# A change to a kernel

A Trainium2 kernel in raw Bass. Each change is traced through the code before it is run; then its result is given, and at the end why.

## The inputs

From the reference program:

~~~python
D_MODEL = 1024
BATCH = 1
SEQ = 256
DEPTH = 1
CONV_WIDTH = 512
CONV_K = 31
HGRN_HEADS = 4
HGRN_DK = 128
HGRN_DV = 128
HGRN_KW = HGRN_HEADS * HGRN_DK
HGRN_VW = HGRN_HEADS * HGRN_DV
CHUNK = 64
MEM_LEN = 256
XA_HEADS = 4
XA_HEAD_DIM = D_MODEL // XA_HEADS
N_GROUPS = 4
EXPERTS_PER_GROUP = 8
N_EXPERTS = N_GROUPS * EXPERTS_PER_GROUP
TOP_K = 2
D_FF = 512
EPS = 1e-6
ROUTER_BIAS_SCALE = 0.01
_COLS = (CONV_WIDTH, CONV_WIDTH, HGRN_KW, HGRN_KW, HGRN_VW, HGRN_VW, D_MODEL, D_MODEL)
IN_COLS = sum(_COLS)
SPLITS = [sum(_COLS[:i]) for i in range(1, len(_COLS))]
DEPTH_2 = 2
GRID_W = 64
CTX_LEN = 256
HEAD_DIM = 64
NA_HEADS = D_MODEL // 2 // HEAD_DIM
NA_WIN_ROWS = 8
NA_WIN_COLS = 16
DIFF_HEAD_DIM = 64
DIFF_V_DIM = 2 * DIFF_HEAD_DIM
DIFF_HEADS = D_MODEL // 2 // DIFF_V_DIM
NA_WIDTH = NA_HEADS * HEAD_DIM
DIFF_QK_WIDTH = DIFF_HEADS * 2 * DIFF_HEAD_DIM
DIFF_V_WIDTH = DIFF_HEADS * DIFF_V_DIM
ATTN_OUT_WIDTH = NA_WIDTH + DIFF_V_WIDTH
CONV_WIDTH_2 = 3
def setup_inputs(seed=0):
    out = dict(first_inputs(seed))
    for name, value in second_inputs(seed + 1).items():
        if name != "x":
            out[name + "_2"] = value
    return out
def setup_inputs(seed=0):
    import zlib
    import numpy as np
    out = dict(_drawn_inputs(seed))
    spreads = {}
    factors = {'norm_mix_g': 2.85,
     'conv_ln_b': 13.709,
     'hgrn_onorm_g': 5.743,
     'norm_xa_g': 8.0,
     'norm_mem_g': 3.864,
     'router_group_b': 64.0,
     'router_expert_b': 21.376,
     'na_rpb_2': 4.899,
     'conv_b': 8.0,
     'conv_ln_g': 8.0,
     'norm_ffn_g': 8.0}
    for name, (base, spread) in spreads.items():
        noise = np.random.default_rng([zlib.crc32(name.encode()), seed]).standard_normal(out[name].shape)
        drawn = base * np.exp(spread * noise) if base else spread * noise
        out[name] = jnp.asarray(drawn.astype(out[name].dtype))
    for name, factor in factors.items():
        out[name] = (out[name] * factor).astype(out[name].dtype)
    return out
~~~

## The kernel

This version passes the check below. Parts that the changes do not touch are left out, as marked.

~~~python
from contextlib import ExitStack
import concourse.bass as bass
from concourse import mybir
F32 = mybir.dt.float32
U32 = mybir.dt.uint32
I32 = mybir.dt.int32
F32R = mybir.dt.float32r
ALU = mybir.AluOpType
ACT = mybir.ActivationFunctionType
AX = mybir.AxisListType
P = 128
T = 256
TT = T // P
D = 1024
KC = D // P
# ... lines 16 to 31 left out
NMOD = 9
NAH, HD = 8, 64
DH = 4
GRID = 64
KEYS = 2 * T
EPS = 1e-6
# ... lines 38 to 86 left out
def program(nc, x_in, mem, norm_mix_g, w_in, conv_w, conv_b, conv_ln_g, conv_ln_b, conv_w_out, hgrn_lb_logits,
# ... lines 88 to 93 left out
    with ctx:
        def sb(name, shape, dt=F32):
            return ctx.enter_context(nc.sbuf_tensor(name, shape, dt))
        def sem(name):
            return ctx.enter_context(nc.semaphore(name))
# ... lines 99 to 128 left out
        means = sb("means", [P, 2, P])
        tmp = sb("tmp", [P, 512])
        eps = sb("eps", [P, 1])
# ... lines 132 to 139 left out
        mod = sb("mod", [P, 2, NMOD, 2, KC])
        mod_scale = sb("mod_scale", [P, 8, KC])
        silu_c = sb("silu_c", [P, KC, 32 + 2 * BATCH - 2])
        small = sb("small", [P, 96])
# ... lines 144 to 150 left out
        lo = ctx.enter_context(nc.psum_tensor("lo", [P, 4, 512], F32))
        hi = ctx.enter_context(nc.psum_tensor("hi", [P, 4, 512], F32))
        ident, flip8, rot = mats[:, 0, :], mats[:, 1, :], mats[:, 2, :]
        def part(at, *shape):
            n = 1
            for s in shape:
                n *= s
            v = scratch[:, at:at + n]
            if len(shape) == 1:
                return v
            if len(shape) == 2:
                return v.rearrange("p (a b) -> p a b", a=shape[0])
            return v.rearrange("p (a b c) -> p a b c", a=shape[0], b=shape[1])
# ... lines 164 to 170 left out
        unit_loaded = [sem(f"unit_loaded{s}") for s in range(RING)]
        unit_used = [sem(f"unit_used{s}") for s in range(RING)]
        x_loaded, mem_loaded, ctx_loaded = sem("x_loaded"), sem("mem_loaded"), sem("ctx_loaded")
        mats_loaded, rows_loaded, consts_loaded, bias_loaded = (sem(n + "_loaded") for n in ("mats", "rows", "consts", "bias"))
        gain_loaded, out_stored = sem("gain_loaded"), sem("out_stored")
        dve_chain, act_chain = sem("dve_chain"), sem("act_chain")
        set_up = sem("set_up")
        cols_turned, cols_ready = sem("cols_turned"), sem("cols_ready")
        col_math = sem("col_math")
        norm_sq, norm_std, norm_xn = sem("norm_sq"), sem("norm_std"), sem("norm_xn")
        norm_turned, norm_ready = sem("norm_turned"), sem("norm_ready")
        x_ready = sem("x_ready")
# ... lines 183 to 299 left out
        cg_sig, upad, acc = part(0, CC, T), part(1024, CC, 286), part(2168, CC, T)
        qT, kT, cum = part(3192, CC, T), part(4216, CC, T), part(5240, CC, T)
        eb = [part(6264, CC, T), part(0, CC, T)]
        qk = [part(7288, CC, T), part(1024, CC, T)]
        grT = part(8312, CC, T)
        vtok = side[:, 1, 0:TT * CW].rearrange("p (t n) -> p t n", t=TT)
        gcT, grT2 = part(9336, KC, T), part(11384, KC, T)
        ST = ht[:, 0:CC, 0:T].rearrange("p h (t s) -> p h t s", t=TT)
        S01 = ht[:, CC:CC + 2, 0:T].rearrange("p a (b s) -> p a b s", b=2)
        oN = part(4216, CC, T)
        reset = gate_b[:]
        merged = side[:, 1, :].rearrange("p (c t) -> p c t", c=KC)
        LEVELS = 7
        xq, xk, xv = part(4096, KC, T), part(6144, KC, T), part(0, TT, D)
# ... lines 314 to 319 stand in the diff
        place, chosen, count = part(4608, TT, EXPERTS + 2), part(4736, TT, EXPERTS), part(4800, TT, EXPERTS)
        before_me, numbers = part(13440, P), part(13440 + P, PLACES)
        key, rank, spill, in_order = (part(4352 + EXPERTS * k, EXPERTS) for k in range(4))
        place_by, comb_by, tallied = part(4480, TT, EXPERTS), part(4544, TT, EXPERTS), part(3840, EXPERTS)
        above, taken, masked = part(8192, EXPERTS, EXPERTS), part(9216, EXPERTS, EXPERTS), part(10240, EXPERTS, EXPERTS)
        dn_w, dn_x = part(5120, UNIT), part(9216, KC, T)
        dn_sg, dn_h = part(11264, 4, T), part(12288, 4, T)
# ... lines 327 to 330 left out
        mrow = [(part(13440 + P + PLACES, 2 * T), tmp[:])[turn_of(m) % 2 if m < MOD_LEVELS else m % 2] for m in range(VECTORS)]
        mrow[16] = part(12288, 2 * T)
# ... lines 333 to 336 left out
        qe, qo, kaT, va = part(0, CC, T), part(1024, CC, T), part(2048, CC, KEYS), part(6144, 4, CW)
# ... lines 338 to 340 left out
        ap_, apt = part(12288, 4, KEYS), htpart(3072, 4, T)
        rawq, rtmp = part(12288, CC, T), part(13312, CC, T)
        dO, dsq = (unit_of(U_ATT + 5)[:, 2048 + 1024 * a:3072 + 1024 * a].rearrange("p (h n) -> p h n", h=CC) for a in range(2))
        bias = side[:, :, :].rearrange("p a (h n) -> p (a h) n", n=T)
# ... lines 345 to 348 left out
        xw = part(8192, KC, 2 * T)
        def att_weights(q):
# ... lines 351 to 354 left out
            home = gate_r[:] if q % 3 == 0 else side_r[:, 0, (q - 1) * D:q * D] if q < 3 else hi_r[:, (q % 3 - 1) * D:q % 3 * D]
            return w, home.rearrange("p (k n) -> p k n", k=2 if by_rows else KC), rest
        xT = x[:, :, :].rearrange("p t d -> p (t d)").rearrange("p (c t) -> p c t", c=KC)
# ... lines 358 to 360 left out
        mix_u = sem("mix_u")
        mix_cg, mix_q, mix_f, mix_v, mix_g, mix_gate = (sem("mix_" + n) for n in ("cg", "q", "f", "v", "g", "gate"))
        mix_fk, mix_ln_f, mix_scan, conv_step = (sem(n) for n in ("mix_fk", "mix_ln_f", "mix_scan", "conv_step"))
        rope_loaded = sem("rope_loaded")
        lev_diff, lev_exp, lev_qk, lev_s, lev_kept = (sem("lev_" + n) for n in ("diff", "exp", "qk", "s", "kept"))
        rms_sq, rms_ms, rms_std = (sem("rms_" + n) for n in ("sq", "ms", "std"))
        fm_turned, fm_copied, mix_mm, mix_math, cn_act = (sem(n) for n in ("fm_turned", "fm_copied", "mix_mm", "mix_math", "cn_act"))
        xa_q, xa_k, xa_v, xa_v1 = (sem("xa_" + n) for n in ("q", "k", "v", "v1"))
        sc_s, sc_nm, sc_e, sc_p, sc_t, sc_pt, sc_pv, sc_o = (sem("sc_" + n) for n in ("s", "nm", "e", "p", "t", "pt", "pv", "o"))
        rt_mm, rt_comb, rt_flag, act_in, act_out = (sem(n) for n in ("rt_mm", "rt_comb", "rt_flag", "act_in", "act_out"))
        ex_onehot, ex_weighted, ex_gathered, ex_hg, ex_sgd, ex_hd, ex_turned, ex_hTd, ex_back_turned, ex_back, ex_yd, ex_done = (
            sem("ex_" + n) for n in ("onehot", "weighted", "gathered", "hg", "sg", "h", "turned", "hT", "back_turned", "back", "y", "done"))
        dn_loaded, dn_gu, dn_sgd, dn_hd, dn_down, dn_added = (sem("dn_" + n) for n in ("loaded", "gu", "sg", "h", "down", "added"))
        moe_done, ex_wcol, ex_ylo = sem("moe_done"), sem("ex_wcol"), sem("ex_ylo")
        ex_order = sem("ex_order")
        wcol = small[:, 84:85]
        md_copied, md_turned, md_cols, md_scales = (sem("md_" + n) for n in ("copied", "turned", "cols", "scales"))
# ... lines 378 to 384 stand in the diff
        at_copied, at_rot, at_math = (sem("at_" + n) for n in ("copied", "rot", "math"))
        at_whi, at_wlo, at_wdone, at_xlo, at_half, at_rope, at_mhi, at_mlo = (
            sem("at_" + n) for n in ("whi", "wlo", "wdone", "xlo", "half", "rope", "mhi", "mlo"))
        na_bias = sem("na_bias")
        df_o, df_n = sem("df_o"), sem("df_n")
        cm_half, cm_out, cm_u, cm_tap, cm_v = (sem("cm_" + n) for n in ("half", "out", "u", "tap", "v"))
        def expert_of(w, at, order="e (p k) n -> p (e k) n"):
            return w[0, at].rearrange(order, p=P)
        @block.sync
        def _(sp):
            sp.dma_start(x[:], x_in[0].rearrange("(t p) d -> p t d", p=P)).then_inc(x_loaded, 16)
            for at, v in ((R_C, c_2), (R_MIX, norm_mix_g), (R_XA, norm_xa_g), (R_MEM, norm_mem_g), (R_FFN, norm_ffn_g),
                          (R_CONVB, conv_b), (R_LNG, conv_ln_g), (R_LNB, conv_ln_b)):
                s = v.rearrange("a (c p) -> (a c) p", p=P)
                sp.dma_start(rows[at:at + s.shape[0], 0, :], s).then_inc(rows_loaded, 16)
            sp.dma_start(rows[R_CCTX:R_END, 0, :], c_ctx_2.rearrange("(c p) -> c p", p=P)).then_inc(rows_loaded, 16)
            def load(n, halves):
                if n >= RING:
                    sp.wait_ge(unit_used[n % RING], n // RING)
                for dst, src in halves():
                    sp.dma_start(dst, src).then_inc(unit_loaded[n % RING], 16)
# ... lines 406 to 411 left out
            def mod_units(m):
                for j in range(2):
                    half = mod_w_2[m // NMOD][D // 2 * j:D // 2 * j + D // 2, D * (m % NMOD):D * (m % NMOD) + D]
# ... lines 415 to 501 left out
        def _(pool):
            pool.wait_ge(rows_loaded, 16 * 17)
            for dst, src in ((masks, k_masks), (desc[:, 0:PER_GROUP + 4 * BATCH], k_desc), (moe_gain, norm_ffn_g[0].rearrange("(p c) -> p c", p=P)), (scratch[:, 13440:13440 + P + PLACES], k_rank)):
                pool.dma_start(dst, src).then_inc(consts_loaded, 16)
# ... lines 506 to 515 left out
            for dst, src in ((cos, k_rope[:, 0, :]), (sin, k_rope[:, 1, :])):
                pool.dma_start(dst, src).then_inc(rope_loaded, 16)
            pool.wait_ge(ex_turned, EX_TURNS)
            for dst, src in ((window, k_window), (lam_in, diff_lambda_2[0].partition_broadcast(P))):
                pool.dma_start(dst, src).then_inc(rope_loaded, 16)
            pool.wait_ge(at_wdone, 3)
            pool.wait_ge(at_xlo, 2 * KC)
            for t in range(TT):
                for r in range(2):
                    for a in range(T // GRID):
                        src = bass.AP(rpb_pad.tensor, (7 + a - 2 * t - r) * P, [[1, GRID], [15 * P, NAH], [1, GRID]])
                        pool.dma_start(bias[GRID * r:GRID * r + GRID, t::2, GRID * a:GRID * a + GRID], src).then_inc(bias_loaded, 16)
# ... lines 528 to 530 left out
        def _(act):
# ... lines 532 to 534 left out
            def norm_stats(r, src, turned=0, ready=None, squares=xn, halves=range(TT)):
                if 0 in halves:
                    link(act.activation(small[:, 82:83], eps[:], ACT.Sqrt))
                if turned:
                    act.wait_ge(norm_turned, turned)
                for t in halves:
                    if ready:
                        act.wait_ge(ready[0], TT * ready[1] - TT + t + 1)
                    act.activation(squares[:, t, :], src[:, t, :], ACT.Square, accum_out=ss[:, t:t + 1]).then_inc(norm_sq, 1)
                    act.wait_ge(norm_sq, TT * r + t + 1)
                    act.activation(std[:, t:t + 1], ss[:, t:t + 1], ACT.Sqrt, bias=eps[:], scale=1.0 / D).then_inc(norm_std, 1)
            def norm_out(i, off, scale, shift=None):
                for c in range(4, KC):
                    act.wait_ge(norm_turned, 4 * i + c // 2 + 1)
                    act.activation(ht[:, c, off:off + T] if off is not None else merged[:, c, :], hi[:, c // 2, (c % 2) * T:(c % 2 + 1) * T], ACT.Identity,
                                   scale=scale[:, c:c + 1], bias=shift[:, c:c + 1] if shift is not None else 0.0
                                   ).then_inc(norm_ready, 1)
            act.dma_start(mats[:], k_mats).then_inc(mats_loaded, 16)
            for at, v in ((R_LB, hgrn_lb_logits), (R_ONORM, hgrn_onorm_g), (R_SUBLN, diff_subln_g_2)):
                s = v.rearrange("a (c p) -> (a c) p", p=P)
                act.dma_start(rows[at:at + s.shape[0], 0, :], s).then_inc(rows_loaded, 16)
            act.dma_start(rows[R_NG2:R_C, 0, :], norm_g_2.rearrange("l j (c p) -> (l j c) p", p=P)).then_inc(rows_loaded, 16)
            act.dma_start(rows[0:R2_END, 1, :], conv_w[0].rearrange("j (c p) -> (j c) p", p=P)).then_inc(rows_loaded, 16)
# ... lines 558 to 564 stand in the diff
            act.activation(silu_c[:, :, 2 * BATCH - 2], col(R_C, KC), ACT.Silu).then_inc(col_math, 1)
            act.activation(silu_c[:, :, 2 * BATCH - 1], col(R_CCTX, KC), ACT.Silu).then_inc(col_math, 1)
            act.activation(lbc[:, 0, :], small[:, 0:CC], ACT.Sigmoid).then_inc(col_math, 1)
            norm_out(0, 0, col(R_MIX, KC))
# ... lines 569 to 571 left out
            def mod_cols(m):
                act.wait_ge(md_turned, turn_of(m) + 1)
                at = 2 * KC * first_of(m)
                act.activation(mod[:].rearrange("p l m v c -> p (l m v c)")[:, at:2 * KC * (m + 1)], tbank[m][:, 0:2 * KC * (m + 1) - at], ACT.Copy).then_inc(md_cols, 1)
            for j in range(10):
                if j in (1, 2, 3, 5):
                    src, dst, fun, done = {1: (lo[:, 2:4, :], cg_sig, ACT.Sigmoid, mix_cg), 2: (lo[:, 0:2, :], qT, ACT.Silu, mix_q),
                                           3: (lo[:, 2:4, :], cum, ACT.Sigmoid, mix_f), 5: (lo[:, 2:4, :], grT, ACT.Silu, mix_g)}[j]
                    wait_used(act, u_in(j))
                    act.activation(dst, src, fun).then_inc(done, 1)
# ... lines 582 to 605 left out
            act.activation(eb[1][:, 0, :], hi[:, 1, 0:T], ACT.Sqrt, bias=eps[:], scale=1.0).then_inc(rms_std, 1)
            act.wait_ge(mix_math, 2)
            for c in range(CC):
                act.activation(acc[:, c, :], acc[:, c, :], ACT.Silu, scale=col(R_LNG + c), bias=col(R_LNB + c)).then_inc(cn_act, 1)
# ... lines 610 to 613 left out
            act.activation(eb[0], eb[0], ACT.Exp, scale=-0.5).then_inc(rms_std, 1)
# ... lines 615 to 664 left out
            for h in range(XH):
                act.wait_ge(sc_nm, h + 1)
                for t in range(TT):
                    act.activation(xp[:, h, t, :], hi[:, h, t * T:t * T + T], ACT.Exp, scale=XD ** -0.5,
                                   bias=small[:, 16 + 2 * h + t:17 + 2 * h + t],
                                   accum_out=small[:, 24 + 2 * h + t:25 + 2 * h + t]).then_inc(sc_e, 1)
# ... lines 671 to 686 left out
            act.activation(rstd_c, hi[:, 0, 0:T], ACT.Sqrt, bias=eps[:], scale=P / D).then_inc(rms_std, 1)
            mod_cols(17)
            act.wait_ge(act_in, 1)
            act.activation(part(4200, TT, GROUPS), part(4192, TT, GROUPS), ACT.Exp).then_inc(act_out, 1)
            act.wait_ge(act_in, 2)
            act.activation(small[:, 34:36], small[:, 32:34], ACT.Exp).then_inc(act_out, 1)
# ... lines 693 to 703 left out
            def expert_out(i):
# ... lines 705 to 707 left out
                for h in range(2):
                    act.activation(y_split[:, 0, h * 512:h * 512 + 512], lo[:, 2 + h, :], ACT.Copy, scale=wcol).then_inc(ex_yd, 1)
            def round_piece(q):
# ... lines 711 to 715 left out
                for n, w, k in parts:
                    act.activation(wp[:, q % SLOTS, 0, k:k + w.shape[1], :], w, ACT.Copy).then_inc(piece_hi, 2 // len(parts))
# ... lines 718 to 737 left out
            for i in range(PAIRS):
                if i == 2:
                    act.wait_ge(md_scales, 1)
                    for c in range(KC):
                        act.wait_ge(un_done, c + 1)
                        act.activation(xs[:, c, 0], u0[:, c], ACT.Identity, bias=mod[:, 0, 0, 1, c:c + 1], scale=1.0).then_inc(xn_hi, 1)
# ... lines 744 to 781 left out
            def norm_hi(use, c, shift, dst, src):
                act.wait_ge(un_done, KC * use + c + 1)
                act.activation(dst, src, ACT.Identity, bias=shift[:, c:c + 1], scale=1.0).then_inc(xn_hi, 1)
# ... lines 785 to 798 left out
            def squares(use, d, e):
                n = KC * use + d
                act.wait_ge(ev_done, e + d + 1)
                if n >= 2:
                    act.wait_ge(st_done, n - 1)
                src = cT if use == 0 else xT
                act.activation(sq[:, d % 2], src[:, d], ACT.Square).then_inc(sq_done, 1)
                if d == KC - 2:
# ... lines 807 to 815 stand in the diff
                    if meanwhile:
                        meanwhile(d)
                    if use is not None:
                        squares(use, d, E_FFN[f] + KC * p)
# ... lines 820 to 832 left out
            def normed(use, shift):
                for c in range(KC):
                    norm_hi(use, c, shift, xs[:, c, 0], un[:, c])
# ... lines 836 to 838 left out
            norm_stats(4, x, squares=part(10240, TT, D))
            for tile in range(EARLY_TILES, FTILES):
# ... lines 841 to 844 left out
                if tile == 20:
                    act.wait_ge(fm_turned, 2)
                    act.activation(xT, hi[:, :, :], ACT.Copy).then_inc(fm_copied, 1)
                early_hidden(tile)
                if tile == 20:
                    act.wait_ge(fm_copied, 2)
                    act.activation(un, xT, ACT.Square).then_inc(rms_sq, 1)
                round_next(up_q(0, tile, 1))
            act.wait_ge(rms_ms, 4)
            act.activation(rstd_x, lo[:, 0, 0:T], ACT.Sqrt, bias=eps[:], scale=P / D).then_inc(rms_std, 1)
# ... lines 855 to 891 left out
            act.activation(small[:, 42:44], small[:, 40:42], ACT.Exp).then_inc(act_out, 1)
# ... lines 893 to 900 left out
            def att_exp(i):
                b = 2 * (i % 2)
                act.wait_ge(sc_nm, XH + i + 1)
                for k in range(2):
                    act.activation(ap_[:, b + k, :], hi[:, b + k, :], ACT.Exp, scale=HD ** -0.5,
                                   bias=small[:, 48 + b + k:49 + b + k],
                                   accum_out=small[:, 52 + b + k:53 + b + k]).then_inc(sc_e, 1)
# ... lines 908 to 931 left out
            act.activation(dsq, dsq, ACT.Exp, scale=-0.5).then_inc(rms_std, 1)
# ... lines 933 to 957 left out
            for c in range(KC):
# ... lines 959 to 964 left out
                act.activation(vm[:, c], ub[:, c % 2], ACT.Copy, scale=col(R3_CONV2 + KC + c, 1, 2)).then_inc(cm_tap, 1)
# ... lines 966 to 973 left out
            def output_squares(d):
                if d:
                    act.wait_ge(fm_turned, 2 + d)
                    for t in range(TT):
                        c = (d - 1) // 2 * P
                        act.activation(cT[:, d - 1, t * P:t * P + P], lo[:, 2 * t + (d - 1) % 2, c:c + P], ACT.Square,
                                       accum_out=small[:, KC * t + d - 1:KC * t + d]).then_inc(fin_sq, 1)
# ... lines 981 to 984 left out
            act.activation(std[:], ss[:], ACT.Sqrt, bias=eps[:], scale=1.0 / D).then_inc(rms_std, 1)
        @block.tensor
        def _(pe):
            def mm(dst, lhsT, rhs, start=True, stop=True, **kw):
                return pe.matmul(dst, lhsT, rhs, start=start, stop=stop, **kw)
            def keep_busy(bank, n):
                for _ in range(n):
                    mm(bank[:, 0:3 * P], ident, mats[:].rearrange("p a n -> p (a n)"), skip_group_check=True)
# ... lines 993 to 1011 left out
            def normed(i):
                pe.wait_ge(norm_ready, KC * (i + 1))
# ... lines 1014 to 1026 left out
            def mod_unit(m, j):
# ... lines 1028 to 1032 left out
                for k in range(4):
                    for c in range(2):
                        for h in range(2):
                            g = 2 * h + k % 2
                            ins = mm(mbank[m][32 * g:32 * g + 32, c * T:c * T + T], silu_c[:, 4 * j + k, 2 * BATCH - 2 - 2 * q:2 * BATCH + 30 - 2 * q],
                                     as_rows(n)[:, k, c * 512 + h * T:c * 512 + h * T + T], q + j + c == 0 and k < 2, j == 1 and k >= 2,
                                     tile_position=(0, 32 * g), skip_group_check=True)
# ... lines 1040 to 1255 left out
            def scatter(i):
                for t in range(TT):
                    for h in range(2):
                        for a in range(2):
                            ins = mm(hi[:, 2 * t + h, :], back_r[:, t * P:t * P + P], y_split[:, a, h * 512:h * 512 + 512], i + a == 0, i == EX_TURNS - 1 and a == 1,
                                     skip_group_check=True)
# ... lines 1262 to 1264 left out
            def places(i, e, n, bank, lhsT, rhs, first, last):
                width = P // experts_in(i)
                ins = mm(lo[width * e:width * e + width, bank, :], lhsT[:, width * e:width * e + width], rhs, first, last,
                         tile_position=(0, width * e), skip_group_check=True)
# ... lines 1269 to 1305 left out
            def early_piece(q):
# ... lines 1307 to 1311 left out
                if d is None:
                    if a == 0 and tile % 4 < 2 and u:
                        pe.wait_ge(ev_done, KC * u)
# ... lines 1315 to 1323 left out
                else:
                    pe.wait_ge(h_lo, 4 * u + 4)
                    if d >= 2:
                        pe.wait_ge(ev_done, KC * u + 2 * d - 2)
# ... lines 1328 to 1436 left out
            def step(q, dst, k, n, rhs):
                ins = mm(dst, wp[:, q % SLOTS, 0, k, :], rhs[:, k].rearrange("p a t -> p (a t)"), k == 0, False, skip_group_check=True)
                if k < len(freed(q)):
                    ins.then_inc(unit_used[freed(q)[k] % RING], 1)
                ins = mm(dst[:, 0:T], wp[:, q % SLOTS, 1, k, :], rhs[:, k, 0], False, k == n - 1, skip_group_check=True)
                if k == n - 1:
                    ins.then_inc(piece_done, 1)
            def piece(q, dst, n, rhs):
                pe.wait_ge(piece_lo, 2 * q + 2)
                for k in range(n):
# ... lines 1447 to 1453 stand in the diff
                    for j in range(3):
                        step(q + j, lo[:, j, :], k, KC, xs)
            def up_tile(f, s, use, stats):
# ... lines 1457 to 1463 left out
                else:
                    if s == 1 and stats is not None:
                        pe.wait_ge(sd_done, stats + 1)
                    for a in range(2):
                        if s + a > 1:
                            piece(up_q(f, s, a), lo[:, 2 * (s % 2) + a, :], KC, xs)
            def squared(use, d):
# ... lines 1471 to 1477 stand in the diff
                piece(q + d, hi[:, d % 4, :], n, hs)
                if use is not None and d >= 2:
                    squared(use, d - 2)
            def first_two_downs(f, q, e, n):
                pe.wait_ge(h_lo, FTILES * f + FTILES - 1)
                pe.wait_ge(ev_done, e - 2)
# ... lines 1484 to 1490 left out
            def turn_out(d):
                pe.wait_ge(ev_done, E_FFN[4] + 2 * KC + d + 1)
                if d >= 2:
                    pe.wait_ge(fin_sq, TT * (d - 1))
                for t in range(TT):
                    c = d // 2 * P
                    ins = pe.transpose(lo[:, 2 * t + d % 2, c:c + P], xT[:, d, t * P:t * P + P], ident)
# ... lines 1498 to 1549 left out
            for d in range(KC):
                q = down_q(0, 2, d)
                if d >= 4:
                    pe.wait_ge(ev_done, 4 * KC + d - 3)
# ... lines 1554 to 1566 left out
            def att_step(q, dst, k, tokens):
                _, home, rest = att_weights(q)
                xh, xl = (v[:, k].rearrange("p a t -> p (a t)")[:, 0:tokens] for v in (xs, hs))
                ins = mm(dst, home[:, k, :], xh, k == 0, False, skip_group_check=True)
                if k == 0:
                    att_first(q, ins)
                mm(dst, home[:, k, :], xl, False, False, skip_group_check=True)
                ins = mm(dst, rest[:, k, :], xh, False, k == KC - 1, skip_group_check=True)
# ... lines 1575 to 1582 left out
            def att_values(q, ps):
                pe.wait_ge(at_wlo, q + 1)
                _, home, rest = att_weights(q)
                for t in range(4):
                    for k in range(2):
                        c = q % 4 * 2 + k
                        xh, xl = (v[:, c, t // 2, t % 2 * P:t % 2 * P + P] for v in (xs, hs))
                        ins = mm(ps[:, t, :], xh, home[:, k, :], c == 0, False, skip_group_check=True)
                        if t + k == 0:
                            att_first(q, ins)
                        mm(ps[:, t, :], xl, home[:, k, :], False, False, skip_group_check=True)
                        ins = mm(ps[:, t, :], xh, rest[:, k, :], False, c == KC - 1, skip_group_check=True)
# ... lines 1595 to 1601 stand in the diff
                for q in range(3):
                    att_step(q, lo[:, q, 0:T], k, T)
            att_piece(3, lo[:, 3, 0:T], T)
            for q in range(4, 8):
# ... lines 1606 to 1696 left out
            mm(lo[:, 0, 0:1], ident, zero[:], skip_group_check=True).then_inc(unit_used[(U_ATT + 5) % RING], 1)
# ... lines 1698 to 1709 left out
            pe.wait_ge(sd_done, 5)
# ... lines 1711 to 1721 left out
        def _(dve):
            link = Link(dve, dve_chain)
            tt, ts, stt = dve.tensor_tensor, dve.tensor_scalar, dve.scalar_tensor_tensor
# ... lines 1725 to 1729 left out
            def norm_rows(r, src):
                for t in range(TT):
                    rstd_of(r, t)
                    dst, rows_in = xn[:, t, :], src[:, t, :]
# ... lines 1734 to 1736 left out
            def norm(i, r, src, off, scale, shift=None, meanwhile=None):
                norm_rows(r, src)
                if meanwhile:
                    meanwhile()
                for c in range(4):
# ... lines 1742 to 1744 left out
                    if shift is None:
                        ins = ts(dst, ps, scale[:, c:c + 1], None, ALU.mult)
                    else:
                        ins = ts(dst, ps, scale[:, c:c + 1], shift[:, c:c + 1], ALU.mult, ALU.add)
                    ins.then_inc(norm_ready, 1)
            def residual(n, dst, signal):
                for k in n:
                    wait_used(dve, k)
                for t in range(TT):
# ... lines 1754 to 1759 stand in the diff
            dve.memset(upad[:, :, 0:TAPS - 1], 0.0).then_inc(set_up, 1)
            link(dve.memset(reset, 1.0))
            link(dve.memset(gate_b[:, 0::CHUNK], 0.0))
# ... lines 1763 to 1767 left out
            tt(small[:, 0:CC], col(R_LB, CC), col(R_LB + CC, CC), ALU.subtract).then_inc(cols_ready, 1)
# ... lines 1769 to 1788 left out
            with dve.Fori(1, TAPS) as j:
                for c in range(CC):
                    dve.wait_ge(conv_step, j * CC + (c + 1 - CC))
                    stt(acc[:, c, :], upad[:, c, bass.ds(j, T)], cols[:, 1, bass.ds(j * CC + c, 1)], acc[:, c, :], ALU.mult, ALU.add
# ... lines 1793 to 1855 left out
            stt(oN, oN, col(R_ONORM), grT, ALU.mult, ALU.mult).then_inc(mix_math, 1)
# ... lines 1857 to 1958 left out
            tt(small[:, 32:34].unsqueeze(2), m2, m1, ALU.subtract).then_inc(act_in, 1)
# ... lines 1960 to 2015 left out
            ts(small[:, 81:82], small[:, 80:81], float(PLACES), None, ALU.is_gt).then_inc(rt_flag, 1)
            dve.wait_ge(rt_flag, 1)
            dve.tensor_copy(overflow[:], small[:, 81:82]).then_inc(rt_flag, 1)
# ... lines 2019 to 2038 left out
            for c in range(KC):
                stt(u0[:, c], cT[:, c], mod_scale[:, 0, c:c + 1], rstd_c, ALU.mult, ALU.mult).then_inc(un_done, 1)
# ... lines 2041 to 2064 left out
            def expert_rest(i):
                for h in range(2):
                    dve.wait_ge(ex_yd, 2 * i + h + 1)
                    y_hi, y_lo = (y_split[:, a, h * 512:h * 512 + 512] for a in range(2))
                    stt(y_lo, lo[:, 2 + h, :], wcol, y_hi.bitcast(F32), ALU.mult, ALU.subtract).then_inc(ex_ylo, 1)
# ... lines 2070 to 2088 left out
            def early_added(q, d, bank):
                dve.wait_ge(piece_done, q + 1)
                stt(cT[:, d], bank, mod[:, 0, 2, 1, d:d + 1], cT[:, d], ALU.mult, ALU.add).then_inc(ev_done, 1)
# ... lines 2092 to 2103 left out
            for i in range(PAIRS):
                expert_places(i)
                if i == 2:
                    for c in range(KC):
                        dve.wait_ge(xn_hi, c + 1)
                        stt(xs[:, c, 1], u0[:, c], mod[:, 0, 0, 1, c:c + 1], xs[:, c, 0].bitcast(F32), ALU.add, ALU.subtract).then_inc(xn_lo, 1)
# ... lines 2110 to 2116 left out
            with dve.If(dve.value_load(overflow[0:1, 0:1], min_val=0, max_val=1)):
# ... lines 2118 to 2125 left out
                with dve.Fori(0, EXPERTS) as e:
# ... lines 2127 to 2131 left out
                    for t in range(TT):
                        for h in range(2):
                            xr = x[:, t, h * 512:h * 512 + 512]
                            ins = stt(xr, hi[:, 2 * t + h, :], comb[:, t, bass.ds(e, 1)], xr, ALU.mult, ALU.add)
# ... lines 2136 to 2169 left out
            rest_piece(EARLY_PIECES + 1)
            early_piece(EARLY_PIECES - 1, False)
            def rest_next(q):
                if follows(q + 3) and (q >= Q_ATTO or q + 3 < Q_ATTO):
                    rest_piece(q + 3)
            def scaled(dst, src, c, scale, rstd_of_all):
                stt(dst, src[:, c], scale[:, c:c + 1], rstd_of_all, ALU.mult, ALU.mult).then_inc(un_done, 1)
            def norm_lo(use, c, shift, src=un):
                dve.wait_ge(xn_hi, KC * use + c + 1)
                stt(xs[:, c, 1], src[:, c], shift[:, c:c + 1], xs[:, c, 0].bitcast(F32), ALU.add, ALU.subtract).then_inc(xn_lo, 1)
# ... lines 2180 to 2186 stand in the diff
                        scaled(un[:, c], src, c, scale, rstd_of_all)
                    if c in meanwhile:
                        rest_piece(meanwhile.index(c))
                    if c:
                        norm_lo(use, c - 1, shift)
# ... lines 2192 to 2210 left out
            def added(q, e, d, dst, g, late):
                dve.wait_ge(piece_done, q + d + 1)
                stt(dst[:, d], hi[:, d % 4, 0:T], g[:, d:d + 1], dst[:, d], ALU.mult, ALU.add).then_inc(ev_half, 1)
                if not late:
                    rest_next(q + d)
                dve.wait_ge(ev_half, e + d + 1 - 5 * KC)
                stt(dst[:, d], hi[:, d % 4, T:2 * T], g[:, d:d + 1], dst[:, d], ALU.mult, ALU.add).then_inc(ev_done, 1)
# ... lines 2218 to 2237 left out
            for t in range(TT):
                stt(x[:, t, :], x[:, t, :], rstd[:, t:t + 1], gate_b[:], ALU.mult, ALU.mult).then_inc(xg_ready, 1)
# ... lines 2240 to 2245 left out
            for d in range(KC):
                if d == 1:
                    dve.wait_ge(rms_std, 4)
                    link(dve.reciprocal(rstd_x, rstd_x))
                early_added(down_q(0, 2, d), d, hi[:, d % 4, 0:T])
                rest_next(down_q(0, 2, d))
                if d:
                    scaled(un[:, d - 1], xT, d - 1, mod_scale[:, 1], rstd_x)
                if d >= 2:
                    norm_lo(1, d - 2, mod[:, 0, 0, 0])
            scaled(un[:, KC - 1], xT, KC - 1, mod_scale[:, 1], rstd_x)
            for c in (KC - 2, KC - 1):
                norm_lo(1, c, mod[:, 0, 0, 0])
            def context_scaled(s):
                if s == 2:
                    inverse(0, rstd_c)
                elif 9 <= s <= 16:
                    scaled(un[:, s - 9], cT, s - 9, mod_scale[:, 3], rstd_c)
# ... lines 2264 to 2266 left out
                w, home, rest = att_weights(q)
                tt(rest, w, home.bitcast(F32), ALU.subtract).then_inc(at_wlo, 1)
            def first_att_lo(d):
# ... lines 2270 to 2279 stand in the diff
            att_lo(3)
            att_lo(4)
            for c in range(KC):
                stt(hs[:, c, 1], un[:, c], mod[:, 0, 3, 1, c:c + 1], xs[:, c, 1].bitcast(F32), ALU.add, ALU.subtract).then_inc(at_xlo, 1)
# ... lines 2284 to 2289 left out
            dve.tensor_reduce(small[:, 40:42], lam_in[:, 0::2, :], AX.X, ALU.add).then_inc(act_in, 1)
# ... lines 2291 to 2297 left out
            tt(bias, bias, window.unsqueeze(1).broadcast_to([P, 2 * NAH, T]), ALU.add).then_inc(na_bias, 1)
# ... lines 2299 to 2301 left out
            lam = small[:, 44:45]
            link(tt(lam, small[:, 42:43], small[:, 43:44], ALU.subtract))
# ... lines 2304 to 2320 left out
            def att_max(i):
# ... lines 2322 to 2324 left out
                ts(small[:, 48 + b:50 + b], small[:, 56 + b:58 + b], -HD ** -0.5, None, ALU.mult).then_inc(sc_nm, 1)
            def att_scale(i):
# ... lines 2327 to 2333 left out
                else:
                    link(ts(ap_[:, b + 1, :], ap_[:, b + 1, :], r[:, 1:2], lam, ALU.mult, ALU.mult))
                    stt(ap_[:, b, :], ap_[:, b, :], r[:, 0:1], ap_[:, b + 1, :], ALU.mult, ALU.subtract).then_inc(sc_p, 2)
# ... lines 2337 to 2363 left out
            stt(mergeT[:, CC:KC, :], dO, subln[:], dsq, ALU.mult, ALU.mult).then_inc(df_n, 1)
            merged_lo(2, slice(3, CC))
            rest_piece(Q_ATTO + 2)
            merged_lo(3, slice(CC, KC))
# ... lines 2368 to 2383 stand in the diff
                tt(hs[:, c, 1], vm[:, c], hs[:, c, 0].bitcast(F32), ALU.subtract).then_inc(xs_lo, 1)
            for c in range(KC):
                i = 3 * c
                dve.wait_ge(cm_half, 2 * c + 1)
# ... lines 2388 to 2399 left out
                link(stt(vm[:, c, 1:T], ub[:, c % 2, 0:T - 1], taps[0], vm[:, c, 1:T], ALU.mult, ALU.add))
                link(stt(vm[:, c, 0:T - 1], ub[:, c % 2, 1:T], taps[2], vm[:, c, 0:T - 1], ALU.mult, ALU.add))
                dve.wait_ge(cm_half, 2 * c + 2)
                tt(sg[:, c % 2], lo[:, (i + 2) % 4, 0:T], sg[:, c % 2], ALU.add).then_inc(cm_out, 1)
                dve.wait_ge(cm_out, i + 3)
                tt(vm[:, c], vm[:, c], sg[:, c % 2], ALU.mult).then_inc(cm_v, 1)
                rest_next(Q_CM + i + 2)
# ... lines 2407 to 2414 stand in the diff
            dve.tensor_reduce(ss[:], small[:, 0:TT * KC].rearrange("p (t d) -> p t d", t=TT), AX.X, ALU.add).then_inc(act_in, 1)
            dve.wait_ge(rms_std, 6)
            link(dve.reciprocal(rstd[:], std[:]))
            dve.wait_ge(gain_loaded, 32)
            for t in range(TT):
                dst, gain = (v.rearrange("p (j b n) -> p b j n", b=2, n=P) for v in (xn[:, t, :], gate_b[:]))
                for b in range(2):
                    ps = lo[:, 2 * t + b, :].rearrange("p (j n) -> p j n", n=P)
                    stt(dst[:, b], ps, rstd[:, t:t + 1], gain[:, b], ALU.mult, ALU.mult).then_inc(out_ready, 1)
# ... lines 2424 to 2484 left out
~~~

## The check

Each version is built for the chip and then run in the instruction-level simulator with its race detector on. The run must end, and the outputs must be finite and agree with the reference within bounds. A version can fail by a data race, a semaphore race, a deadlock, NaN or inf, wrong values, a read of memory that it has not written, or a refusal by the build. The simulator fills memory that was never written with NaN and refuses most reads of bytes that still belong to an earlier tile.

## Change 1, to the kernel above

~~~diff
--- before.py
+++ after.py
@@ -314,6 +314,8 @@
         xp, xpt, xo = part(2048, XH, TT, T), part(12 * D, 2, 2, T), part(4096, KC, T)
         sg, ub, sq = part(12288, 2, T), part(12800, 2, T), part(13312, 2, T)
         rstd_x, rstd_c = part(13824, T), part(14080, T)
+        quarter, eps_q = part(13824, T // 4), small[:, 88:89]
+        rstd_all = lo[:, 3, T:2 * T]
         lg = part(4096, TT, GROUPS + EXPERTS)
         hg, onehot, weighted = part(0, KC, 2 * PLACES), part(1024, TT, 2, PLACES), part(1280, TT, 2, PLACES)
         ex_sg, ex_h, ex_hT, summed = part(1536, FF), tmp[:], part(2048, 4, 2 * PLACES), part(3584, T)
@@ -378,7 +380,7 @@
         ffn_gu, ffn_dn = sem("ffn_gu"), sem("ffn_dn")
         piece_hi, piece_lo, piece_done = (sem("piece_" + n) for n in ("hi", "lo", "done"))
         g_half, g_sum, g_silu, u_sum, h_mul, h_hi, h_lo = (sem(n) for n in ("g_half", "g_sum", "g_silu", "u_sum", "h_mul", "h_hi", "h_lo"))
-        ev_half, ev_done, sq_done, st_done, sd_done, rs_done = (sem(n) for n in ("ev_half", "ev_done", "sq_done", "st_done", "sd_done", "rs_done"))
+        ev_half, ev_done, sq_done, st_done, sd_done, rs_done, rb_done = (sem(n) for n in ("ev_half", "ev_done", "sq_done", "st_done", "sd_done", "rs_done", "rb_done"))
         un_done, xn_hi, xn_lo = sem("un_done"), sem("xn_hi"), sem("xn_lo")
         xg_ready, fin_sq, out_ready = (sem(n) for n in ("xg_ready", "fin_sq", "out_ready"))
         xs_hi, xs_lo, gs_hi, gs_lo, ds_hi, ds_lo = (sem(n) for n in ("xs_hi", "xs_lo", "gs_hi", "gs_lo", "ds_hi", "ds_lo"))
@@ -558,7 +560,7 @@
             act.dma_start(rows[0:R3_CONV2, 2, :], mod_b_2[0].rearrange("(c p) -> c p", p=P)).then_inc(rows_loaded, 16)
             act.dma_start(rows[R3_CONV2:R3_END, 2, :], conv_w_2[0].rearrange("j (c p) -> (j c) p", p=P)).then_inc(rows_loaded, 16)
             act.dma_start(rows[0:R4_END, 3, :], mod_b_2[1].rearrange("(c p) -> c p", p=P)).then_inc(rows_loaded, 16)
-            act.wait_ge(set_up, 5)
+            act.wait_ge(set_up, 6)
             act.wait_ge(x_loaded, 16)
             norm_stats(0, x, 0)
             act.wait_ge(cols_ready, 5)
@@ -807,9 +809,12 @@
                     link(act.activation(small[:, 82:83], eps[:], ACT.Sqrt))
             def deviation(use):
                 act.wait_ge(st_done, KC * (use + 1))
+                if use > 1:
+                    act.wait_ge(rb_done, use - 1)
                 if use:
-                    act.wait_ge(rs_done, use)
-                act.activation(rstd_x if use else rstd_c, lo[:, 3, 0:T], ACT.Sqrt, bias=eps[:], scale=P / D).then_inc(sd_done, 1)
+                    act.activation(quarter, lo[:, 3, 0:T // 4], ACT.Sqrt, bias=eps_q, scale=P / D / (P * P)).then_inc(sd_done, 1)
+                else:
+                    act.activation(rstd_c, lo[:, 3, 0:T], ACT.Sqrt, bias=eps[:], scale=P / D).then_inc(sd_done, 1)
             def downs(f, p, use=None, meanwhile=None):
                 for d in range(KC):
                     round_next(down_q(f, p, d))
@@ -1447,7 +1452,9 @@
                     step(q, dst, k, n, rhs)
             def first_three(q, use):
                 if use != 1:
-                    keep_busy(lo[:, 0], 5)
+                    keep_busy(lo[:, 0], 3)
+                    spread(use)
+                    keep_busy(lo[:, 0], 3)
                 pe.wait_ge(piece_lo, 2 * q + 6)
                 for k in range(KC):
                     pe.wait_ge(xn_lo, KC * use + k + 1)
@@ -1471,7 +1478,19 @@
                 if d == KC - 1:
                     keep_busy(lo[:, 0], 2)
                 pe.wait_ge(sq_done, KC * use + d + 1)
-                mm(lo[:, 3, 0:T], means[:, 1, :], sq[:, d % 2], d == 0, d == KC - 1, skip_group_check=True).then_inc(st_done, 1)
+                if use == 0:
+                    ins = mm(lo[:, 3, 0:T], means[:, 1, :], sq[:, d % 2], d == 0, d == KC - 1, skip_group_check=True)
+                else:
+                    for g in range(4):
+                        ins = mm(lo[32 * g:32 * g + 32, 3, 0:T // 4], means[:, 1, 0:32], sq[:, d % 2, g * T // 4:(g + 1) * T // 4], d == 0, d == KC - 1,
+                                 tile_position=(0, 32 * g), skip_group_check=True)
+                ins.then_inc(st_done, 1)
+            def spread(use):
+                pe.wait_ge(rs_done, use + 1)
+                for g in range(4):
+                    ins = mm(rstd_all[:, g * T // 4:(g + 1) * T // 4], means[32 * g:32 * g + 1, 1, :], quarter[32 * g:32 * g + 1, :],
+                             tile_position=(32 * g, 0), skip_group_check=True)
+                ins.then_inc(rb_done, 1)
             def down(q, e, d, n, use):
                 if e + d >= 4:
                     pe.wait_ge(ev_done, e + d - 3)
@@ -1595,7 +1614,9 @@
                         if q == APIECES - 1 and (t, k) == (1, 1):
                             ins.then_inc(at_half, 1)
                 ins.then_inc(at_wdone, 1)
-            keep_busy(lo[:, 0], 5)
+            keep_busy(lo[:, 0], 3)
+            spread(1)
+            keep_busy(lo[:, 0], 3)
             pe.wait_ge(at_wlo, 3)
             for k in range(KC):
                 pe.wait_ge(at_xlo, k + 1)
@@ -1754,6 +1775,7 @@
                     ps = hi[:, 2 * t:2 * t + 2, :].rearrange("p a n -> p (a n)")
                     tt(dst[:, t, :], ps, dst[:, t, :], ALU.add).then_inc(signal, 1)
             dve.memset(eps[:], EPS).then_inc(set_up, 1)
+            dve.memset(eps_q, EPS / (P * P)).then_inc(set_up, 1)
             dve.memset(means[:, 0, :], 1.0 / CW).then_inc(set_up, 1)
             dve.memset(means[:, 1, :], 1.0 / P).then_inc(set_up, 1)
             dve.memset(silu_c[:], 0.0).then_inc(set_up, 1)
@@ -2180,7 +2202,10 @@
             def inverse(use, dst):
                 dve.wait_ge(sd_done, use + 1)
                 dve.reciprocal(dst, dst).then_inc(rs_done, 1)
-                dve.wait_ge(rs_done, use + 1)
+                if use:
+                    dve.wait_ge(rb_done, use)
+                else:
+                    dve.wait_ge(rs_done, 1)
             def normed(use, src, scale, shift, rstd_of_all, meanwhile=()):
                 for c in range(KC + 1):
                     if c < KC:
@@ -2270,10 +2295,10 @@
                 if d >= 5:
                     att_lo(d - 5)
             ffn(1, xT, mod[:, 0, 2, 0], first_att_lo, context_scaled)
-            inverse(1, rstd_x)
+            inverse(1, quarter)
             for c in range(KC + 1):
                 if c < KC:
-                    scaled(xw[:, c, 0:T], xT, c, mod_scale[:, 2], rstd_x)
+                    scaled(xw[:, c, 0:T], xT, c, mod_scale[:, 2], rstd_all)
                 if c:
                     dve.wait_ge(xn_hi, 3 * KC + c)
                     stt(hs[:, c - 1, 0], xw[:, c - 1, 0:T], mod[:, 0, 3, 0, c - 1:c], xs[:, c - 1, 0].bitcast(F32), ALU.add, ALU.subtract).then_inc(at_xlo, 1)
@@ -2368,16 +2393,16 @@
             rest_piece(Q_ATTO + 3)
             for d in range(KC):
                 added(Q_ATTO, E_ATTO, d, xT, mod[:, 0, 5, 0], True)
-            inverse(2, rstd_x)
-            normed(2 + 2, xT, mod_scale[:, 4], mod[:, 0, 6, 0], rstd_x)
+            inverse(2, quarter)
+            normed(2 + 2, xT, mod_scale[:, 4], mod[:, 0, 6, 0], rstd_all)
             rest_piece(Q_FFN[2] + 3)
             ffn(2, xT, mod[:, 0, 8, 0])
-            inverse(3, rstd_x)
-            normed(5, xT, mod_scale[:, 5], mod[:, 1, 0, 0], rstd_x)
+            inverse(3, quarter)
+            normed(5, xT, mod_scale[:, 5], mod[:, 1, 0, 0], rstd_all)
             rest_piece(Q_FFN[3] + 3)
             ffn(3, xT, mod[:, 1, 2, 0])
-            inverse(4, rstd_x)
-            normed(6, xT, mod_scale[:, 6], mod[:, 1, 3, 0], rstd_x)
+            inverse(4, quarter)
+            normed(6, xT, mod_scale[:, 6], mod[:, 1, 3, 0], rstd_all)
             rest_piece(Q_CM + 3)
             def cm_hidden_lo(c):
                 dve.wait_ge(xs_hi, 6 + c + 1)
@@ -2407,8 +2432,8 @@
             cm_hidden_lo(KC - 1)
             for d in range(KC):
                 added(Q_CMO, E_CMO, d, xT, mod[:, 1, 5, 0], True)
-            inverse(5, rstd_x)
-            normed(7, xT, mod_scale[:, 7], mod[:, 1, 6, 0], rstd_x)
+            inverse(5, quarter)
+            normed(7, xT, mod_scale[:, 7], mod[:, 1, 6, 0], rstd_all)
             rest_piece(Q_FFN[4] + 3)
             ffn(4, xT, mod[:, 1, 8, 0])
             dve.wait_ge(fin_sq, TT * KC)
~~~

### Trace

1. The diff in order:
   - Names: `quarter` = scratch 13824..13887, `eps_q` = small column 88, `rstd_all` = bank 3 of `lo`, columns 256..511; semaphore `rb_done`.
   - ACT: `set_up` wait goes from 5 to 6. `deviation` writes `quarter` for use ≥ 1 and waits `rb_done` for use > 1.
   - PE: `first_three` gets `spread(use)`. `squared` becomes four column-tiled matmuls for use ≥ 1. `spread` is new: four K=1 matmuls into `rstd_all`. The attention stage gets `spread(1)`.
   - DVE: one more memset; `inverse` waits `rb_done`; five norms read `rstd_all`.

2. Set-up count. The printed increments are `eps`, `eps_q`, two `means`, `silu_c`, `upad`: six, matching `act.wait_ge(set_up, 6)`. ACT therefore sees `eps_q` before its first use as a bias. Other waits on `set_up`, if any, and other users of column 88 are in omitted lines. Column 88 lies inside the 96 columns of `small`.

3. Statistics. For g=0, `means[:, 1, 0:32]` is K=128, M=32 and writes partitions 0..31, columns 0..63, from tokens 0..63. For g=3, partitions 96..127 take tokens 192..255. Output partition 32g matches `tile_position=(0, 32 * g)`. Could the four `start` flags at d=0 clear one another? The Trainium skill's PSUM page gives the clear as bank × written quadrants, and each g has its own quadrant, so no. Column tiles may also share a bank. All 128 partitions of columns 0..63 are written, so ACT reads no stale word. The increment of `st_done` is on g=3 only; the skill's TensorE page says matmuls finish in program order, so `sq` is free when it fires.

4. Values. PSUM holds sum/P. ACT takes sqrt(sum/P · P/D/P² + EPS/P²) = sqrt(var+eps)/P. The reciprocal is P·rstd, and the K=1 product with 1/P gives rstd on all 128 partitions. For g=2, row 64 of `quarter` holds tokens 128..191 and goes to `rstd_all` columns 128..191. The scaling closes.

5. Is the `use` passed to `first_three` the index that `inverse` has? `first_three` waits `xn_lo` at `KC * use + k + 1`. The printed `xn_lo` increments are the 8 in the pair loop, 8 from `norm_lo(1, ...)`, then the later `normed` calls; attention increments `at_xlo` instead. So `normed(2 + 2, ...)` raises `xn_lo` from 16 to 24, which is PE use 2. `inverse(2)` raises `rs_done` to 3, which `spread(2)` awaits. `inverse(5)` gives 6, which `spread(5)` awaits. The apparent mismatch of 4 against 2 is only the `xn_hi` numbering.

6. Deadlock over `rb_done`. `spread(1)` waits `rs_done` ≥ 2, from `inverse(0)` and `inverse(1)`; `inverse(1)` waits `sd_done` 2, and that waits `st_done` 16, all from PE work before `spread(1)`. DVE then waits `rb_done` ≥ 1, which PE gives without needing DVE further. `first_att_lo` stands before `inverse(1)`, and the `at_wlo` wait after `spread(1)`. For use 5, `deviation` needs `rb_done` ≥ 4 from `spread(4)`, long past. No cycle in the printed lines.

7. Reuse of `quarter`. `deviation(2)` overwrites it after `rb_done` ≥ 1, so `spread(1)` has read it. For use 1 the bytes were `rstd_x`, last read by DVE in `scaled(un, ..., rstd_x)`. The later `ev_done` increments on the same FIFO queue lead to `sq_done` and `st_done`, so they order ACT's write. The dropped `rs_done` wait leaves nothing open: `rstd_c` at 14080 does not overlap.

8. DVE reads of bank 3. `scaled` takes SBUF `src`, a pointer scalar and PSUM `rstd_all`: one PSUM tensor, legal. During these reads PE runs `keep_busy` in bank 0 and the first pieces in banks 0..2. Bank 3 is written again in attention by `att_piece(3, lo[:, 3, 0:T], T)`, after the loop that waits `at_xlo` up to 8; that increment follows the last `scaled` on DVE. The FFN and CM pieces wait all `xn_lo` likewise. Closed.

9. The four matmuls of `spread` against one another. The lines are
   `mm(rstd_all[:, g * T // 4:(g + 1) * T // 4], means[32 * g:32 * g + 1, 1, :], quarter[32 * g:32 * g + 1, :], tile_position=(32 * g, 0), ...)`.
   Run by hand: g=0 is row tile 0, columns 256..319; g=1 row tile 32, columns 320..383; g=2 row tile 64, columns 384..447; g=3 row tile 96, columns 448..511. Each writes all 128 partitions, hence all four quadrants, of bank 3. Nothing stands between them: `rb_done` rises only on g=3.
   Do disjoint columns suffice? The Trainium skill's PSUM page says different row tiles cannot access one bank at the same time, that software must synchronise them, and that two such writes into one bank × quadrant raise the collision error at four or more fp32 columns. Here there are 64 columns.
   Does program order close it? The TensorE page says matmuls on distinct row groups run concurrently, starting about 4 ns apart. In-order completion does not keep the streams apart.

10. Does a start flag matter in `spread`? Each of the four clears only bits, and each range is written once without accumulation, so data would stand if the writes were serial. That leaves the overlap of step 9 as the sole issue.

11. Weighing. Counts, values, deadlock and the DVE and ACT accesses to bank 3 close on the printed lines. The row-tile overlap is met first in `spread(1)` at attention and again for uses 2 to 5. A checker that orders all matmuls by their queue would let it through, and the results would then be right. By the stated hardware rule it is a PSUM bank conflict with no ordering, so the forecast is a race, with considerable doubt.

Verdict before the run: it fails with a data race (chance of passing: 45 in 100).

### Result

The version failed with a data race.

~~~text
PsumBankConflict: PSUM bank conflict (core 0): PE WRITE(lo) and the earlier PE WRITE(lo) both use PSUM bank 3, partitions 0-31, and nothing orders them: the earlier instruction is PE instruction #5693 and engine PE is only synchronized with PE instructions through #5689. PSUM collision: two Tensor Engine matmuls from different row tiles (stationary operands at SBUF partitions 0 and 32, tiling mode 32x128) write the same PSUM bank quadrant (partitions 0-127 and 0-127) without ordering. The PE array runs different row tiles of one tiling mode concurrently; on trn2 this is NRT error 1004 (PSUM_COLLISION) at 4 or more fp32 columns per matmul and silently wrong sums at 1-2 columns.
Prior Instruction I-11108 :  PE Matmult wait:S[rs_done]>=2 out=[dt.float32@lo_set+1792:[[2048, 128], [1, 64]]] in=[dt.float32@scratch_set+13824:[[14336, 1], [1, 64]], dt.float32@means_set+128:[[256, 1], [1, 128]]] start_tensor_calc=True stop_tensor_calc=True tile_size=(32, 128) tile_position=(0, 0) 
Current Instruction I-11109 :  PE Matmult out=[dt.float32@lo_set+1856:[[2048, 128], [1, 64]]] in=[dt.float32@scratch_set+472576:[[14336, 1], [1, 64]], dt.float32@means_set+8320:[[256, 1], [1, 128]]] start_tensor_calc=True stop_tensor_calc=True tile_size=(32, 128) tile_position=(32, 0) 
~~~

## Trying a fix

Step 9 found it: I-11108 and I-11109 are g=0 and g=1 of `spread(1)`, stationary operands at partitions 0 and 32, both writing bank 3. PE is synchronized only through #5689. Each later row tile must wait for its predecessor's completion; counting every matmul on `rb_done` supplies that.

~~~diff
--- before.py
+++ after.py
@@ -811,5 +811,5 @@
                 act.wait_ge(st_done, KC * (use + 1))
                 if use > 1:
-                    act.wait_ge(rb_done, use - 1)
+                    act.wait_ge(rb_done, 4 * (use - 1))
                 if use:
                     act.activation(quarter, lo[:, 3, 0:T // 4], ACT.Sqrt, bias=eps_q, scale=P / D / (P * P)).then_inc(sd_done, 1)
@@ -1489,7 +1489,8 @@
                 pe.wait_ge(rs_done, use + 1)
                 for g in range(4):
-                    ins = mm(rstd_all[:, g * T // 4:(g + 1) * T // 4], means[32 * g:32 * g + 1, 1, :], quarter[32 * g:32 * g + 1, :],
-                             tile_position=(32 * g, 0), skip_group_check=True)
-                ins.then_inc(rb_done, 1)
+                    if g:
+                        pe.wait_ge(rb_done, 4 * (use - 1) + g)
+                    mm(rstd_all[:, g * T // 4:(g + 1) * T // 4], means[32 * g:32 * g + 1, 1, :], quarter[32 * g:32 * g + 1, :],
+                       tile_position=(32 * g, 0), skip_group_check=True).then_inc(rb_done, 1)
             def down(q, e, d, n, use):
                 if e + d >= 4:
@@ -2204,5 +2205,5 @@
                 dve.reciprocal(dst, dst).then_inc(rs_done, 1)
                 if use:
-                    dve.wait_ge(rb_done, use)
+                    dve.wait_ge(rb_done, 4 * use)
                 else:
                     dve.wait_ge(rs_done, 1)
~~~

Each spread now raises `rb_done` by four, and g=1 to 3 wait for the preceding matmul, so no two row tiles overlap. Uses 1 to 5 end at 4, 8, 12, 16 and 20, matching DVE's `4 * use` and ACT's `4 * (use - 1)`. Every PE wait is met by an earlier PE matmul, so it adds no cycle. The residual risk is a later fault in bank 3 or in left-out lines that the first race hid. Chance of passing: 87 in 100.

The patched version passed the check.

The patch passes the check and cures the fault: each later row tile waits for the completion of the one before, and the `rb_done` counts on ACT and DVE match. The patched version was not run on a chip. It gives up the overlap of the four matmuls in each `spread`, which row tiles that write one bank quadrant cannot have. No run tested the new `4 * (use - 1)` wait in `deviation` or `4 * use` in `inverse` alone.

## Why change 1 failed

The deciding rule stands in both the message and the Trainium skill's PSUM page: different row tiles of one tiling mode may not write one bank quadrant at once, disjoint columns or not, and software must order them. Queue order does not. Before the change the statistics used all 128 rows of `means`, a single row tile, and no `spread` existed. By that page, a chip raises error 1004 when such writes overlap; the failing version was not run on a chip.

The trace in hindsight. The forecast was right, and step 9 decided it.

Step 11 left open a checker that orders matmuls by queue; the result settles that this one does not across row tiles. The column-tiled statistics of step 3 stand unchanged in the patched version, so the check accepts them.

Step 2 left other `set_up` waits and other users of column 88 to omitted lines. Step 5 inferred the `use` values without printed `first_three` call sites. The counts 4 to 20 of the patch rest on the same left-out lines; the pass agrees with them.

To carry over. When a change issues matmuls of one tiling mode at different row positions (`tile_position=(32 * g, 0)`) with no wait between them, check that no two of them write the same PSUM bank quadrant; disjoint columns and queue order do not protect them.
